# A change to a kernel

A Trainium2 kernel in Tile for eight cores. Each change is traced through the code before it is run; then its result is given, and at the end why.

## The inputs

From the reference program:

~~~python
D_MODEL = 1024
BATCH = 1
SEQ = 512
DEPTH = 2
N_META = 16
D_CONV = D_MODEL
CONV_WIDTH = 31
D_RWKV = D_MODEL
HEAD_SIZE = 64
N_RWKV_HEADS = D_RWKV // HEAD_SIZE
RANK_W = 64
RANK_A = 64
RANK_G = 128
D_FF = 2816
LN_EPS = 1e-5
GN_EPS = 64e-5
ALPHA = (2 * DEPTH) ** 0.25
BETA = (8 * DEPTH) ** -0.25
RWKV_COLS = 3 * D_RWKV + RANK_W + RANK_A + RANK_G
N_IN = 2 * D_CONV + RWKV_COLS + 2 * D_MODEL
kernel_name = "hybrid_conformer_rwkv7_macaron_deepnorm"
_drawn_inputs = setup_float32
def setup_float32(seed: int = 0) -> dict:
    key = jax.random.key(0)
    ks = iter(jax.random.split(key, 40))
    nrm = lambda shape, s: jax.random.normal(next(ks), shape, jnp.float32) * s
    gain = lambda shape: 1.0 + nrm(shape, 0.02)
    D, F, Ld = D_MODEL, D_FF, DEPTH
    return {
        "x": nrm((BATCH, SEQ, D), 1.0),
        "meta_tokens": nrm((N_META, D), 1.0),
        "ln1_g": gain((Ld, D)), "ln1_b": nrm((Ld, D), 0.02),
        "ffn1_wg": nrm((Ld, D, F), D ** -0.5),
        "ffn1_wu": nrm((Ld, D, F), D ** -0.5),
        "ffn1_wd": nrm((Ld, F, D), F ** -0.5 * BETA),
        "w_in": nrm((Ld, D, N_IN), D ** -0.5),
        "time_mix": jax.random.uniform(next(ks), (Ld, RWKV_COLS), jnp.float32),
        "conv_w": nrm((Ld, CONV_WIDTH, D_CONV), CONV_WIDTH ** -0.5),
        "conv_b": nrm((Ld, D_CONV), 0.02),
        "conv_ln_g": gain((Ld, D_CONV)), "conv_ln_b": nrm((Ld, D_CONV), 0.02),
        "conv_wo": nrm((Ld, D_CONV, D), D_CONV ** -0.5),
        "w0": jax.random.uniform(next(ks), (Ld, D_RWKV), jnp.float32, -6.0, 1.0),
        "w_up": nrm((Ld, RANK_W, D_RWKV), 0.5 * RANK_W ** -0.5),
        "a0": nrm((Ld, D_RWKV), 0.1),
        "a_up": nrm((Ld, RANK_A, D_RWKV), RANK_A ** -0.5),
        "g_up": nrm((Ld, RANK_G, D_RWKV), RANK_G ** -0.5),
        "k_k": 0.85 + nrm((Ld, D_RWKV), 0.02),
        "k_a": gain((Ld, D_RWKV)),
        "r_k": nrm((Ld, N_RWKV_HEADS, HEAD_SIZE), 0.1),
        "lnx_g": gain((Ld, D_RWKV)), "lnx_b": nrm((Ld, D_RWKV), 0.02),
        "rwkv_wo": nrm((Ld, D_RWKV, D), D_RWKV ** -0.5),
        "w_out": nrm((Ld, D, D), D ** -0.5 * BETA),
        "ln2_g": gain((Ld, D)), "ln2_b": nrm((Ld, D), 0.02),
        "ffn2_wg": nrm((Ld, D, F), D ** -0.5),
        "ffn2_wu": nrm((Ld, D, F), D ** -0.5),
        "ffn2_wd": nrm((Ld, F, D), F ** -0.5 * BETA),
        "ln3_g": gain((Ld, D)), "ln3_b": nrm((Ld, D), 0.02),
    }
def setup_float32(seed=0):
    import zlib
    import numpy as np
    out = dict(_drawn_inputs(seed))
    spreads = {}
    factors = {'conv_b': 8.0,
     'conv_ln_g': 8.0,
     'conv_ln_b': 8.0,
     'w_up': 8.0,
     'a0': 8.0,
     'k_k': 8.0,
     'k_a': 8.0,
     'lnx_g': 8.0,
     'lnx_b': 8.0}
    for name, (base, spread) in spreads.items():
        noise = np.random.default_rng([zlib.crc32(name.encode()), seed]).standard_normal(out[name].shape)
        drawn = base * np.exp(spread * noise) if base else spread * noise
        out[name] = __import__('jax').numpy.asarray(drawn.astype(out[name].dtype))
    for name, factor in factors.items():
        out[name] = (out[name] * factor).astype(out[name].dtype)
    return out
def setup_inputs():
    return {k: jnp.asarray(v).astype(jnp.bfloat16) for k, v in setup_float32(0).items()}
~~~

## The kernel

This version passes the check below. Parts that the changes do not touch are left out, as marked.

~~~python
import math
import ml_dtypes
import numpy as np
import concourse.bass as bass
from concourse import mybir
AF = mybir.ActivationFunctionType
ALU = mybir.AluOpType
BF = mybir.dt.bfloat16
F32 = mybir.dt.float32
I32 = mybir.dt.int32
G8 = [list(range(8))]
AX = ("core_a", "core_b", "hbm")
P = 128
D = 1024
KT = 8
FS = 352
NTOK = 528
META = 16
C = 88
PIECES = [(0, 264), (264, 264)]
ALPHA = 4.0 ** 0.25
LN_EPS = 1e-5
GN_EPS = 64e-5
MT = [(0, 128), (128, 128), (256, 96)]
NBUF = {"f": 18, "b": 25}
PUMP_US = 2.0
LEVELS = [1, 2, 4, 8, 16, 32, 64]
LDK = -0.5 * math.exp(-0.5)
def input_shard_spec():
    s = {}
    for f in ("ffn1", "ffn2"):
        s[f + "_wg"] = (None, None, AX)
        s[f + "_wu"] = (None, None, AX)
        s[f + "_wd"] = (None, AX, None)
    for nm in ("w0", "a0", "k_k", "k_a", "lnx_g", "lnx_b", "conv_b"):
        s[nm] = (None, AX)
    s["r_k"] = (None, AX, None)
    for nm in ("conv_w", "w_up", "a_up", "g_up"):
        s[nm] = (None, None, AX)
    return s
def _consts():
    cols = []
    off = {}
    def add(name, a):
        b = np.zeros((P, a.shape[1]), np.float32)
        b[: a.shape[0]] = a
        off[name] = (sum(x.shape[1] for x in cols), a.shape[1])
        cols.append(b)
    eye = np.eye(P)
    bd = np.kron(np.eye(2), np.ones((64, 64)))
# ... lines 51 to 66 left out
    add("eye4", np.tile(np.eye(32), (4, 1)))
# ... lines 68 to 71 left out
def kernel(tc, ins, outs):
    nc = tc.nc
    V, S, T_, GP, SY = nc.vector, nc.scalar, nc.tensor, nc.gpsimd, nc.sync
    ctab, coff = _consts()
    NCST = ctab.shape[1]
    cdram = nc.inline_tensor(ctab.astype(ml_dtypes.bfloat16), name="ctab")
    from contextlib import ExitStack
    with ExitStack() as es:
        cp = es.enter_context(tc.sbuf_pool(name="cst", bufs=1))
# ... lines 81 to 83 left out
        def sb(shape, dt, tag, bufs=2):
            return sp.tile(shape, dt, name=tag, tag=tag, bufs=NBUF.get(tag, bufs))
        def big(rows, cols):
            return sp.tile([P, 2112], BF, name="big", tag="big", bufs=4)[:rows, :cols]
        def ps(dt=F32):
            return pp.tile([P, 512 if dt == F32 else 1024], dt, name="ps", tag="ps", bufs=8)
        pend = []
        def last_pe():
            pe = [i for i in nc.all_instructions() if "Mat" in type(i).__name__]
            return pe[-1] if pe else None
        def pump(k=1):
            for _ in range(k):
                if pend:
                    pend.pop(0)[1](last_pe())
        def flush(key):
            while any(q[0] == key for q in pend):
                pump()
        class Interleave:
            def __init__(self):
                self.th = []
                self.ev = {}
                self.eng = {}
                self.seen = 0
                self.work = 0.0
            def add(self, gen, ready=0.0):
                self.th.append([ready, len(self.th), gen, None])
            def cost(self):
                ins_ = list(nc.all_instructions())
                new, self.seen = ins_[self.seen :], len(ins_)
                c = {}
                for i in new:
                    e = i.engine
                    if not len(i.outs) or "DMA" in type(i).__name__:
                        continue
                    try:
                        n = math.prod(q[1] for q in list(i.outs[0].ap)[1:])
                    except Exception:
                        continue
                    if e == mybir.EngineType.PE:
                        t = max(0.028, n * 0.00052)
                    elif e == mybir.EngineType.DVE:
                        t = 0.07 + n * 0.00104
                    elif e == mybir.EngineType.Activation:
                        t = 0.1 + n * 0.0008
                    else:
                        t = 0.1 + n * 0.002
                    c[e] = c.get(e, 0) + t
                return c
            def run(self):
                E = mybir.EngineType
                self.cost()
                while self.th:
                    live = [t for t in self.th if t[3] is None or t[3] in self.ev]
                    for t in live:
                        if t[3] is not None:
                            t[0] = max(t[0], self.ev[t[3]])
                            t[3] = None
                    t = min(live, key=lambda t: (t[0], t[1]))
                    self.now = t
                    try:
                        y = next(t[2])
                    except StopIteration:
                        y = None
                        self.th.remove(t)
                    c = self.cost()
                    e = t[0]
                    pe = c.get(E.PE, 0)
                    if E.PE in c:
                        e = max(e, self.eng.get(E.PE, 0)) + c.pop(E.PE)
                        self.eng[E.PE] = e
                    end = e
                    for g, w in c.items():
                        x = max(e, self.eng.get(g, 0)) + w
                        self.eng[g] = x
                        end = max(end, x)
                    t[0] = end + 0.25
                    if isinstance(y, tuple):
                        t[3] = y
                    elif y is not None:
                        t[0] += y
                    self.work += pe
                    if self.work > PUMP_US:
                        pump()
                        self.work = min(self.work - PUMP_US, PUMP_US)
            def post(self, key):
                self.ev[key] = self.now[0]
        IL = Interleave()
        spid = SY.partition_id()
        gpid = GP.partition_id()
        vpid = V.partition_id()
        cst = cp.tile([P, NCST], BF, name="cst")
        xin = wp.tile([P, 4, D], BF, name="xin", tag="o_w_out", bufs=1)
        xme = big(META, D)
        vrA = cp.tile([P, P], BF, name="vrA")
        vrB = cp.tile([32, P], BF, name="vrB")
        vrC = cp.tile([62, P], BF, name="vrC")
        def K(name, rows=P):
            o, w = coff[name]
            return cst[:rows, o : o + w]
        def dma(out, in_, eng=None, after=None):
            i = (eng or SY).dma_start(out=out, in_=in_)
            if after is not None:
                tc.add_manual_dep(
                    i.ins, after.name,
                    mybir.DependencyInfo(mybir.DependencyClass.Sync, mybir.DependencyReason.DATA),
                    reason="throttle",
                )
            return i
        dma(xme, ins["meta_tokens"][:, :])
        for j in range(4):
            dma(xin[:, j, :], ins["x"][0, j * P : (j + 1) * P, :])
            if j == 0:
                dma(cst[:], cdram[:, :])
        def later(key, out, in_):
            pend.append((key, lambda after: dma(out, in_, after=after)))
        def load_ffn(l, f):
            key = "ffn%d%s" % (l, f)
            alt = (l, f) == (1, "ffn1")
            gu = wp.tile([P, 2, KT, FS], BF, name="gu", tag="o_conv_wo" if alt else "gu", bufs=1)
            wg, wu = gu[:, 0], gu[:, 1]
            wd = wp.tile([P, 3, D], BF, name="wd", tag="o_rwkv_wo" if alt else "wd", bufs=1)
            for hf in range(2):
                for w, nm in ((wg, "_wg"), (wu, "_wu")):
                    k0 = 4 * hf
                    later(key, w[:, k0 : k0 + 4], ins[f + nm][l, k0 * P : (k0 + 4) * P].rearrange("(k p) f -> p k f", p=P))
            later(key, wd[:, 0:2, :], ins[f + "_wd"][l, 0:256].rearrange("(k p) f -> p k f", p=P))
            later(key, wd[:96, 2, :], ins[f + "_wd"][l, 256:352])
            ffnw[l, 0 if f == "ffn1" else 1] = (wg, wu, wd, key)
        SEC = [3072, 2048, 4096, 0, 1024, 5376, 6400]
        def load_mix(l):
            key = "mix%d" % l
            wi = wp.tile([P, 7, KT, P], BF, name="wi", tag="wi", bufs=1)
            wl = wp.tile([P, KT, 256], BF, name="wl", tag="wl", bufs=1)
            wup = wp.tile([P, P], BF, name="wup", tag="wup", bufs=1)
            gup = wp.tile([P, P], BF, name="gup", tag="gup", bufs=1)
            later(key, wl[:], ins["w_in"][l, :, 5120:5376].rearrange("(k p) f -> p k f", p=P))
            later(key, wup[0:64, :], ins["w_up"][l])
            later(key, wup[64:128, :], ins["a_up"][l])
            later(key, gup[:], ins["g_up"][l])
            for s, o in enumerate(SEC):
                later(key, wi[:, s], ins["w_in"][l, :, bass.ds(spid * P + o, P)].rearrange("(k p) f -> p k f", p=P))
            mixw[l] = (wi, wl, wup, gup, key)
        def load_out(l):
            key = "out%d" % l
            r = []
            for nm in ("conv_wo", "rwkv_wo", "w_out"):
                w = wp.tile([P, KT, D], BF, name="o_" + nm, tag="o_" + nm, bufs=1)
                v = ins[nm][l].rearrange("(k p) f -> p k f", p=P)
                for q in range(4):
                    later(key, w[:, 2 * q : 2 * q + 2, :], v[:, 2 * q : 2 * q + 2, :])
                r.append(w)
            outw[l] = (*r, key)
# ... lines 236 to 252 left out
        h0T = wp.tile([P, KT, NTOK], BF, name="h0T", tag="o_rwkv_wo", bufs=1)
        def tr_in(src, rows, col):
            pt = ps(BF)
            for k in range(KT):
                T_.transpose(pt[:, k * P : k * P + rows], src[:rows, k * P : (k + 1) * P], K("ident")[:rows, :rows])
            v = pt[:].rearrange("p (k t) -> p k t", k=KT)[:, :, :rows]
            return v, h0T[:, :, col : col + rows]
# ... lines 260 to 267 left out
        vA = cp.tile([P, P], F32, name="vA")
        vB = cp.tile([P, 32], F32, name="vB")
        vC = cp.tile([P, 2, 4, 8], BF, name="vC")
        vD = cp.tile([P, 32], F32, name="vD")
        bdr = [cp.tile([P, P], BF, name="bdr%d" % l) for l in range(2)]
        wcv = [cp.tile([P, 32, 32], BF, name="wcv%d" % l) for l in range(2)]
        def vecA(v, l):
            return vA[:, v * 16 + l * 8 : v * 16 + l * 8 + 8]
        NB = {n: j for j, n in enumerate(("w0", "a0", "k_k", "k_a", "r_k", "lnx_g", "lnx_b", "conv_b"))}
        def vecB(nm, l):
            j = 2 * NB[nm] + l
            return vB[:, j : j + 1]
        def vectors():
            pt = ps(BF)
            T_.transpose(pt[:, 0:P], vrA[:], K("ident"))
            V.tensor_copy(vA[:], pt[:, 0:P])
            pt = ps(BF)
            T_.transpose(pt[:, 0:32], vrB[:], K("ident")[:32, :32])
            V.tensor_copy(vB[:], pt[:, 0:32])
            V.tensor_scalar(vD[:, 0:4], vB[:, 0:4], scalar1=0.5, scalar2=None, op0=ALU.mult)
            V.tensor_scalar(vD[:, 4:6], vB[:, 6:8], scalar1=0.5, scalar2=None, op0=ALU.mult)
            V.tensor_scalar(vD[:, 6:8], vB[:, 6:8], scalar1=-0.5, scalar2=1.0, op0=ALU.mult, op1=ALU.add)
            V.tensor_scalar(vD[:, 8:10], vB[:, 4:6], scalar1=0.5, scalar2=None, op0=ALU.mult)
            V.tensor_scalar(vD[:, 10:12], vB[:, 4:6], scalar1=-1.0, scalar2=None, op0=ALU.mult)
            for l in range(2):
                V.tensor_scalar(bdr[l][:], K("bdm"), scalar1=vecB("r_k", l), scalar2=None, op0=ALU.mult)
            V.tensor_scalar(vD[:, 16:26], vB[:, 16:26], scalar1=-1.0, scalar2=1.0, op0=ALU.mult, op1=ALU.add)
            pt = ps(BF)
            T_.transpose(pt[:, 0:62], vrC[:], K("ident")[:62, :62])
            cw = cp.tile([P, 2, 32], BF, name="cw")
            V.memset(cw[:], 0.0)
            V.tensor_scalar(cw[:, :, 0:31], pt[:, 0:62].rearrange("p (l t) -> p l t", l=2), scalar1=0.5, scalar2=None, op0=ALU.mult)
            for j in range(4):
                for g in range(4):
                    GP.tensor_copy(
                        vC[32 * j : 32 * j + 32, :, g, :],
                        cw[32 * g : 32 * g + 32, :, :].rearrange("p l (q j) -> p l q j", j=4)[:, :, :, j],
                    )
            for l in range(2):
                GP.tensor_tensor(
                    wcv[l][:],
                    K("eye4").unsqueeze(1).broadcast_to([P, 32, 32]),
                    vC[:, l].rearrange("p g q -> p (g q)").unsqueeze(2).broadcast_to([P, 32, 32]),
                    op=ALU.mult,
                )
        def rn(ap, n):
            return ap.rearrange("p (r n) -> p r n", n=n)
        def exchange(pi, out, in_, **kw):
            with tc.collective(replica_groups=G8, shared_outs=[out], sems=1, stream="p%d" % pi) as cc:
                (r,) = cc.sems
                inc = cc.remote_dma_broadcast_einops(out, in_, remote_sem=r, **kw)
                cc.wait_inc(r, inc, acquire=[out])
            yield 2.2
        def rsqrt(v, rows, N, eps, tag):
            x = sb([P, N], F32, tag + "x")[:rows]
            V.tensor_scalar(x, v, scalar1=eps, scalar2=None, op0=ALU.add)
            y = sb([P, N], F32, tag + "y", 3)[:rows]
            V.tensor_scalar(y.bitcast(I32), x.bitcast(I32), scalar1=-0.5, scalar2=1597463007.0, op0=ALU.mult, op1=ALU.add)
            a = sb([P, N], F32, tag + "a")[:rows]
            for _ in range(2):
                V.scalar_tensor_tensor(a, y, -0.5, y, op0=ALU.mult, op1=ALU.mult)
                V.tensor_tensor(a, a, x, op=ALU.mult)
                V.scalar_tensor_tensor(y, a, 1.5, y, op0=ALU.add, op1=ALU.mult)
            return y
        hs = [None] * len(PIECES)
        def norm(x, xb, n, l, gi, bi, out):
            mp = ps()
# ... lines 335 to 351 left out
        def ffn(pi, l, f, rhs):
            t0, T = PIECES[pi]
            n = T // 8
            wg, wu, wd, key = ffnw[l, f]
            flush(key)
            ff = []
            for m, (c0, M) in enumerate(MT):
                g, u = ps(), ps()
                for k in range(KT):
                    T_.matmul(g[:M, :T], lhsT=wg[:, k, c0 : c0 + M], rhs=rhs(k), start=k == 0, stop=k == KT - 1)
                yield -0.25
                for k in range(KT):
                    T_.matmul(u[:M, :T], lhsT=wu[:, k, c0 : c0 + M], rhs=rhs(k), start=k == 0, stop=k == KT - 1)
                th = sb([P, T], F32, "fth", 2)
                S.activation(th[:M], g[:M, :T], AF.Tanh, scale=0.5)
                V.scalar_tensor_tensor(th[:M], th[:M], 1.0, g[:M, :T], op0=ALU.add, op1=ALU.mult)
                fm = sb([P, T], BF, "ff%d" % m)
                V.tensor_tensor(fm[:M], th[:M], u[:M, :T], op=ALU.mult)
                ff.append(fm)
                yield
            snd = big(P, 8 * KT * n).rearrange("p (r k n) -> p r k n", r=8, k=KT)
            for o in range(KT):
                y = ps()
                for m, (c0, M) in enumerate(MT):
                    T_.matmul(y[:, :T], lhsT=wd[:M, m, o * P : (o + 1) * P], rhs=ff[m][:M], start=m == 0, stop=m == 2)
                if o % 2 == 0:
                    S.copy(snd[:, :, o, :], rn(y[:, :T], n))
                else:
                    V.tensor_copy(snd[:, :, o, :], rn(y[:, :T], n))
                yield -0.6
            rcv = big(P, 8 * KT * n).rearrange("p (r f) -> p r f", r=8)
            yield from exchange(pi, rcv, snd.rearrange("p r k n -> p r (k n)"), rearrange="R p S f -> S p R f")
            return rcv
        def ffn_norm(pi, l, f, rcv, gi, bi, lowrank=False, final=False):
            t0, T = PIECES[pi]
            n = T // 8
            sm = ps()
            for r in range(8):
                T_.matmul(sm[:, :T], lhsT=K("ident"), rhs=rcv[:, r, :], start=r == 0, stop=r == 7)
            return (yield from resid_norm(pi, l, sm, 0.25, gi, bi, lowrank, final))
        def resid_norm(pi, l, sm, scale, gi, bi, lowrank=False, final=False):
            t0, T = PIECES[pi]
            n = T // 8
            x = sb([P, KT, n], F32, "lx")
            smv = sm[:, :T].rearrange("p (k n) -> p k n", n=n)
            V.scalar_tensor_tensor(x[:], smv, scale, hs[pi][:], op0=ALU.mult, op1=ALU.add)
            xb = sb([P, KT, n], BF, "b")
            S.copy(xb[:], x[:])
            W = KT + 2 if lowrank else KT
            hb = sb([P, W, n], BF, "hb")
            yield
            yield from norm(x[:], xb, n, l, gi, bi, hb[:, 0:KT, :])
            if final:
                return hb
            h = sb([P, KT, n], F32, "hs", 3)
            GP.tensor_scalar(h[:], hb[:, 0:KT, :], scalar1=ALPHA, scalar2=0.0, op0=ALU.mult, op1=ALU.add)
            hs[pi] = h
            if lowrank:
                wl = mixw[l][1]
                lp = ps()
                for i in range(2):
                    for k in range(KT):
                        T_.matmul(lp[:, i * n : (i + 1) * n], lhsT=wl[:, k, i * P : (i + 1) * P], rhs=hb[:, k, :], start=k == 0, stop=k == KT - 1)
                S.copy(hb[:, KT:, :], lp[:, : 2 * n].rearrange("p (k n) -> p k n", n=n))
            hT = sb([P, 8, W, n], BF, "hT")
            yield from exchange(pi, hT[:].rearrange("p r k n -> p r (k n)"), hb[:].rearrange("p k n -> p (k n)"), repeat="R p f -> S p R f")
            return hT
        zprev = {}
        uprev = {}
        state = {}
        def mix_in(pi, l, hT):
            t0, T = PIECES[pi]
            n = T // 8
            nch = T // C
            wi, wl, wup, gup, key = mixw[l]
            flush(key)
            def proj(s):
                z = ps()
                for k in range(KT):
                    T_.matmul(z[:, :T], lhsT=wi[:, s, k, :], rhs=hT[:, :, k, :], start=k == 0, stop=k == KT - 1)
                return z
            def tmix(key, src, col, dt, out=None):
                zt = zprev.pop((l, key), None)
                if zt is None:
                    zt = sb([P, 1 + T], BF, "zt%s" % key, 2)
                    V.memset(zt[:, 0:1], 0.0)
                tm = vB[:, col : col + 1]
                ot = vD[:, col : col + 1]
                if len(src.shape) == 3:
                    S.activation(rn(zt[:, 1:], n), src, AF.Identity, scale=tm)
                else:
                    S.activation(zt[:, 1:], src, AF.Identity, scale=tm)
                if pi + 1 < len(PIECES):
                    zn = sb([P, 1 + PIECES[pi + 1][1]], BF, "zt%s" % key, 2)
                    S.copy(zn[:, 0:1], zt[:, T : T + 1])
                    zprev[l, key] = zn
                o = sb([P, T], dt, "f" if dt == F32 else "b")
                if len(src.shape) == 3:
                    V.scalar_tensor_tensor(rn(o[:], n), src, ot, rn(zt[:, 0:T], n), op0=ALU.mult, op1=ALU.add)
                else:
                    V.scalar_tensor_tensor(o[:], src, ot, zt[:, 0:T], op0=ALU.mult, op1=ALU.add)
                return o
            za = tmix("lw", hT[:, :, KT, :], 22 + 2 * l, BF)
            zg = tmix("lg", hT[:, :, KT + 1, :], 23 + 2 * l, BF)
            S.activation(za[0:64], za[0:64], AF.Tanh)
            S.activation(zg[:], zg[:], AF.Tanh, scale=0.5)
            GP.tensor_scalar(zg[:], zg[:], scalar1=1.0, scalar2=0.0, op0=ALU.add, op1=ALU.add)
            yield
            xw = ps()
# ... lines 461 to 478 left out
            S.activation(ta[:], xa[:, :T], AF.Tanh, scale=0.5, bias=vD[:, 2 + l : 3 + l])
            gs = sb([P, T], BF, "b")
            S.activation(gs[:], gt[:, :T], AF.Copy, scale=0.5)
            yield
            zk = proj(0)
            km = tmix("k", zk[:, :T], 16 + 3 * l + 1, F32)
            yield -0.5
            zr = proj(1)
            rm = tmix("r", zr[:, :T], 16 + 3 * l + 0, F32)
            yield -0.5
            zv = proj(2)
            vm = tmix("v", zv[:, :T], 16 + 3 * l + 2, BF)
            IL.post(("z", pi, l))
            yield
            def c3(t):
                return t[:].rearrange("p (c t) -> p c t", t=C)
            sqk = sb([P, T], BF, "b")
            S.activation(sqk[:], km[:], AF.Square, scale=vecB("k_k", l))
# ... lines 497 to 502 left out
            inv = sb([C, nch, 2], F32, "inv")
            V.tensor_scalar(inv[:], n2[:C, : 2 * nch].rearrange("p (c h) -> p c h", h=2), scalar1=1e-24, scalar2=None, op0=ALU.max)
            V.reciprocal(inv[:], inv[:])
            minv = sb([C, 2, nch, C], BF, "minv", 2)
            for h in range(2):
                GP.tensor_tensor(
                    minv[:, h],
                    K("msu", C).unsqueeze(1).broadcast_to([C, nch, C]),
# ... lines 511 to 515 left out
            yield
            at = sb([P, nch, C], BF, "b")
            V.scalar_tensor_tensor(at[:], c3(km), vD[:, 10 + l : 11 + l], ec[:, :, 0:C], op0=ALU.mult, op1=ALU.mult)
            bt = sb([P, nch, C], BF, "b")
            V.scalar_tensor_tensor(bt[:], c3(ab), vD[:, 8 + l : 9 + l], ei[:], op0=ALU.mult, op1=ALU.mult)
# ... lines 521 to 526 left out
            bo = sb([P, T], BF, "b")
            GP.tensor_tensor(bo[:], rm[:], k2[:], op=ALU.mult)
            yield -0.3
            bg = big(C, nch * 640)
            rhs_t = bg[:, : nch * 256].rearrange("p (c h d) -> p c h d", h=2, d=128)
            tok = bg[:, nch * 256 :].rearrange("p (c q d) -> p c q d", q=3, d=P)
            for c in range(nch):
                pt = ps(BF)
                for q, srct in enumerate((at[:, c, :], vm[:, c * C : (c + 1) * C], bt[:, c, :], kt[:, c, :])):
                    T_.transpose(pt[:C, q * P : (q + 1) * P], srct, K("ident"))
                S.copy(tok[:, c], pt[:C, P : 4 * P].rearrange("p (q d) -> p q d", d=P))
                V.tensor_copy(rhs_t[:, c, :, 0:64], pt[:C, 0:P].rearrange("p (h d) -> p h d", d=64))
            yield -0.8
            prods = big(C, 4 * 2 * T).rearrange("p (x h c t) -> p x h c t", x=4, h=2, t=C)
            def bmask(nm):
                return K(nm, C).unsqueeze(1).broadcast_to([C, nch, C])
            def prod(lhs, rhs, x, h):
                a = ps()
                hp = slice(64 * h, 64 * h + 64)
                for c in range(nch):
                    T_.matmul(a[:C, c * C : (c + 1) * C], lhsT=lhs[hp, c, :], rhs=rhs[hp, c, :], start=True, stop=True)
                v = a[:C, :T].rearrange("p (c t) -> p c t", t=C)
                if x == 0:
                    V.tensor_tensor(prods[:, x, h], v, minv[:, h], op=ALU.mult)
                else:
                    S.copy(prods[:, x, h], v)
            for h in range(2):
                prod(bt, at, 0, h)
            yield -1.0
            for x, (lhs, rhs) in enumerate(((kt, at), (bt, rt), (kt, rt))):
                for h in range(2):
                    prod(lhs, rhs, x + 1, h)
                yield -1.2
            nt, akt, art, arkt = (prods[:, x] for x in range(4))
            def late_masks():
                m6 = lambda nm, k: K(nm, C).unsqueeze(1).broadcast_to([C, k, C])
                v = akt.rearrange("p h c t -> p (h c) t")
                V.tensor_tensor(v, v, m6("msu", 2 * nch), op=ALU.mult)
                v = prods[:, 2:4].rearrange("p x h c t -> p (x h c) t")
                V.tensor_tensor(v, v, m6("miu", 4 * nch), op=ALU.mult)
            I = K("ident", C)[:, :C]
            I6 = I.unsqueeze(1).broadcast_to([C, 2 * nch, C])
            tt = sb([C, 2, nch, C], BF, "tt", 4)
            ttT = sb([C, 2, nch, C], BF, "ttT", 4)
            tv = lambda t: t.rearrange("p h c t -> p (h c) t")
            V.tensor_tensor(tv(ttT[:]), tv(nt), K("m1t", C).unsqueeze(1).broadcast_to([C, 2 * nch, C]), op=ALU.mult)
            V.tensor_tensor(tv(ttT[:]), tv(ttT[:]), I6, op=ALU.add)
            for h in range(2):
                a = ps(BF)
                for c in range(nch):
                    T_.transpose(a[:C, c * C : (c + 1) * C], ttT[:, h, c, :], I)
                S.copy(tt[:, h], a[:C, :T].rearrange("p (c t) -> p c t", t=C))
            yield
            for b in LEVELS[1:5]:
# ... lines 581 to 607 left out
            HC = [(h, c) for h in range(2) for c in range(nch)]
# ... lines 609 to 625 left out
            R = C - 64
# ... lines 627 to 692 left out
                st = sb([P, P], BF, "st", 5)
                V.memset(st[:], 0.0)
            for c in range(nch):
# ... lines 696 to 700 left out
                s2 = sb([P, P], BF, "st", 5)
                V.scalar_tensor_tensor(s2[:], mp[:, :P], ec[:, c, C : C + 1], tcn[:], op0=ALU.mult, op1=ALU.add)
                st = s2
                yield
            state[l] = st
            IL.post(("state", pi, l))
            yb = sb([P, T], BF, "b")
            S.copy(yb[:], yp[:, :T])
            yield
            yc = ps()
# ... lines 711 to 726 left out
            for c in range(nch):
                T_.transpose(rb[:, c * C : (c + 1) * C], rse[:, 2 * c : 2 * c + 2, :].rearrange("p h d -> p (h d)"), K("ident", C)[:, :C])
            V.tensor_tensor(ycs[:], rb[:, :T], ycs[:], op=ALU.mult)
            ysn = sb([P, T], BF, "b")
            V.tensor_tensor(ysn[:], ycs[:], bv[:], op=ALU.add)
            yr = sb([P, 8, n], BF, "yrcv")
            yield from exchange(pi, yr[:], rn(ysn[:], n), rearrange="R p S f -> S p R f")
            return yr
        def mix_conv(pi, l, hT):
            t0, T = PIECES[pi]
            n = T // 8
            wi = mixw[l][0]
            def proj(s):
                z = ps()
                for k in range(KT):
                    T_.matmul(z[:, :T], lhsT=wi[:, s, k, :], rhs=hT[:, :, k, :], start=k == 0, stop=k == KT - 1)
                return z
            snd = sb([P, 8, 3, n], BF, "cs_snd", 2)
            za = proj(3)
            yield -0.25
            zb = proj(4)
            ub = uprev.pop(l, None)
            if ub is None:
                ub = sb([P, T + 32], BF, "ub")
                V.memset(ub[:], 0.0)
            th = sb([P, T], F32, "f")
            S.activation(th[:], zb[:, :T], AF.Tanh, scale=0.5)
            V.scalar_tensor_tensor(ub[:, 30 : 30 + T], th[:], 1.0, za[:, :T], op0=ALU.add, op1=ALU.mult)
            if pi + 1 < len(PIECES):
                un = sb([P, PIECES[pi + 1][1] + 32], BF, "ub")
                V.memset(un[:, 30:], 0.0)
                V.tensor_copy(un[:, 0:30], ub[:, T : T + 30])
                uprev[l] = un
                IL.post(("u", pi, l))
            ug = sb([P, 4, T + 28], BF, "ug", 1)
            for g in range(4):
                for j in range(4):
                    o_, i_ = ug[32 * j : 32 * j + 32, g, :], ub[32 * g : 32 * g + 32, j : j + T + 28]
                    GP.tensor_copy(o_, i_)
            yield
            cv = ps()
            for q in range(8):
                for g in range(4):
                    T_.matmul(cv[32 * g : 32 * g + 32, :T], lhsT=wcv[l][:, g * 8 + q, :], rhs=ug[:, g, 4 * q : 4 * q + T], start=q == 0, stop=q == 7)
            S.activation(snd[:, :, 0, :], rn(cv[:, :T], n), AF.Identity, bias=vecB("conv_b", l))
            for j in range(2):
                yield
                z = proj(5 + j)
                S.activation(snd[:, :, 1 + j, :], rn(z[:, :T], n), AF.Tanh, scale=0.5)
            rc = sb([P, 8, 3, n], BF, "cs_rcv")
            yield from exchange(pi, rc[:].rearrange("p r k n -> p r (k n)"), snd[:].rearrange("p r k n -> p r (k n)"), rearrange="R p S f -> S p R f")
            return rc
        def outproj(w, rhs, n):
            y = ps()
            for o in range(KT):
                for k in range(KT):
                    T_.matmul(y[:, o * n : (o + 1) * n], lhsT=w[:, k, o * P : (o + 1) * P], rhs=rhs[:, k, :], start=k == 0, stop=k == KT - 1)
            return y
        def mix_own(pi, l, rc):
            t0, T = PIECES[pi]
            n = T // 8
            flush(outw[l][3])
            cwo = outw[l][0]
            pre = sb([P, KT, n], F32, "f")
            u = rc[:, :, 0, :]
            yield from norm(u, u, n, l, 6, 7, pre[:])
            th = sb([P, KT, n], F32, "f")
            S.activation(th[:], pre[:], AF.Tanh, scale=0.5)
            us = sb([P, KT, n], BF, "b")
            V.scalar_tensor_tensor(us[:], th[:], 1.0, pre[:], op0=ALU.add, op1=ALU.mult)
            yield
            yc = outproj(cwo, us, n)
            h1 = sb([P, KT, n], F32, "f")
            V.scalar_tensor_tensor(h1[:], rc[:, :, 1, :], 1.0, yc[:, :T].rearrange("p (k n) -> p k n", n=n), op0=ALU.add, op1=ALU.mult)
            return h1
        def mix_out(pi, l, rc, yr, h1):
            t0, T = PIECES[pi]
            n = T // 8
            _, rwo, wout, _ = outw[l]
            y2 = outproj(rwo, yr, n)
            h2 = sb([P, KT, n], F32, "f")
            V.scalar_tensor_tensor(h2[:], rc[:, :, 2, :], 1.0, y2[:, :T].rearrange("p (k n) -> p k n", n=n), op0=ALU.add, op1=ALU.mult)
            hm = sb([P, KT, n], BF, "b")
            V.scalar_tensor_tensor(hm[:], h1[:], 0.5, h2[:], op0=ALU.mult, op1=ALU.add)
            yield
            m = outproj(wout, hm, n)
            return (yield from resid_norm(pi, l, m, 0.5, 2, 3))
        np_ = len(PIECES)
        for pi, (t0, T) in enumerate(PIECES):
            n = T // 8
            h = sb([P, KT, n], F32, "hs", 3)
            V.tensor_scalar(h[:], h0T[:, :, bass.ds(vpid * n + t0, n)], scalar1=ALPHA, scalar2=None, op0=ALU.mult)
            hs[pi] = h
        def conv_thread(pi, l, hT, box):
            if pi > 0:
                yield ("u", pi - 1, l)
            rc = yield from mix_conv(pi, l, hT)
            h1 = yield from mix_own(pi, l, rc)
            box.append((rc, h1))
            IL.post(("conv", pi, l))
        def main(pi):
            t0, T = PIECES[pi]
            n = T // 8
            lead = pi == 0
            hT = None
            for l in range(2):
                if l == 0:
                    rhs = lambda k: h0T[:, k, t0 : t0 + T]
                else:
                    rhs = lambda k, h=hT: h[:, :, k, :]
                rcv = yield from ffn(pi, l, 0, rhs)
                if lead:
                    if l == 0:
                        vectors()
                    load_out(l)
                    load_ffn(l, "ffn2")
                hx = yield from ffn_norm(pi, l, 0, rcv, 0, 1, lowrank=True)
                box = []
                IL.add(conv_thread(pi, l, hx, box), IL.now[0] + 1.0)
                if pi > 0:
                    yield ("z", pi - 1, l)
                yr = yield from mix_in(pi, l, hx)
                yield ("conv", pi, l)
                rc, h1 = box[0]
                if lead and l == 0:
                    load_ffn(1, "ffn1")
                    load_mix(1)
                hT = yield from mix_out(pi, l, rc, yr, h1)
                rcv = yield from ffn(pi, l, 1, lambda k, h=hT: h[:, :, k, :])
                hT = yield from ffn_norm(pi, l, 1, rcv, 4, 5, final=l == 1)
            pt = ps(BF)
            for k in range(KT):
                T_.transpose(pt[:n, k * P : (k + 1) * P], hT[:, k, :], K("ident"))
            to = big(n, D)
            S.copy(to, pt[:n, :])
            al = wp.tile([n, 8, D], BF, name="al%d" % pi, tag="o_conv_wo" if pi % 2 else "o_rwkv_wo", bufs=1)
            yield from exchange(pi, al[:], to, repeat="R p f -> S p R f")
            o = outs[0][0]
            if t0 == 0:
                dma(o[0 : n - META, :], al[META:n, 0, :])
                dma(o[n - META : T - META, :].rearrange("(r p) d -> p r d", p=n), al[:, 1:8, :])
            else:
                dma(o[t0 - META : t0 - META + T, :].rearrange("(r p) d -> p r d", p=n), al[:, :, :])
        for pi in range(np_):
            IL.add(main(pi))
        with tc.manual_schedule(engines={mybir.EngineType.PE, mybir.EngineType.DVE, mybir.EngineType.Activation, mybir.EngineType.SP}):
            IL.run()
~~~

## The check

Each version is built for the chip and then run in the instruction-level simulator with its race detector on. The run must end, and the outputs must be finite and agree with the reference within bounds. A version can fail by a data race, a semaphore race, a deadlock, NaN or inf, wrong values, a read of memory that it has not written, or a refusal by the build. The simulator fills memory that was never written with NaN and refuses most reads of bytes that still belong to an earlier tile. Tile gives a tile its slot at its first write; tiles of one tag take their slots in the order in which the code first writes them, while other ready work may be reordered; a deadlock over slots is found when the kernel is built. The race detector takes semaphore waits and drains, with what follows from them, as order. Queue order serves between TensorE's matmuls and transposes, except in the row-tile case below; on another engine it does not order a compute instruction's write after an earlier compute instruction's read, whatever the distance. It also counts as data races, when nothing orders them, two engines on one PSUM bank and 32-partition quadrant, reads included; two matmuls from different row tiles of one tiling mode into one bank and quadrant; and two Pool instructions in which different Q7 cores both read or both write the same 16 partitions, the cores being counted from each operand's start partition. A wait on an engine's compute instruction covers its earlier compute instructions. Most reads of SBUF or PSUM bytes last written under another tensor's name are refused, padding included.

## Change 1, to the kernel above

~~~diff
--- before.py
+++ after.py
@@ -23,6 +23,7 @@
 GN_EPS = 64e-5
 MT = [(0, 128), (128, 128), (256, 96)]
 NBUF = {"f": 18, "b": 25}
+OBS = None
 PUMP_US = 2.0
 LEVELS = [1, 2, 4, 8, 16, 32, 64]
 LDK = -0.5 * math.exp(-0.5)
@@ -105,30 +106,61 @@
                 self.eng = {}
                 self.seen = 0
                 self.work = 0.0
-            def add(self, gen, ready=0.0):
-                self.th.append([ready, len(self.th), gen, None])
-            def cost(self):
+                self.avail = {}
+                self.link = 0.0
+                self.warm = 0.0
+            def add(self, gen, prio, ready=0.0):
+                self.th.append([ready, len(self.th), gen, None, prio])
+            def prio(self, p):
+                self.now[4] = p
+            @staticmethod
+            def tensor(a):
+                ap = getattr(a, "bass_ap", None)
+                t = getattr(ap, "tensor", None)
+                return getattr(t, "name", None)
+            def cost(self, t0=0.0):
+                E = mybir.EngineType
                 ins_ = list(nc.all_instructions())
                 new, self.seen = ins_[self.seen :], len(ins_)
-                c = {}
+                if OBS and hasattr(self, "now"):
+                    OBS(new, self.now)
+                end, pe = t0, 0.0
                 for i in new:
                     e = i.engine
-                    if not len(i.outs) or "DMA" in type(i).__name__:
+                    if not len(i.outs) or "DMA" in type(i).__name__ or e not in (E.PE, E.DVE, E.Activation, E.Pool):
                         continue
                     try:
                         n = math.prod(q[1] for q in list(i.outs[0].ap)[1:])
+                        names = [self.tensor(x) for x in i.ins]
+                        out = self.tensor(i.outs[0])
+                        small = i.outs[0].dtype == BF and not any("ps_" in (x or "") for x in names + [out])
                     except Exception:
                         continue
-                    if e == mybir.EngineType.PE:
-                        t = max(0.028, n * 0.00052)
-                    elif e == mybir.EngineType.DVE:
-                        t = 0.07 + n * 0.00104
-                    elif e == mybir.EngineType.Activation:
-                        t = 0.1 + n * 0.0008
+                    if out is None:
+                        continue
+                    st = max([self.eng.get(e, 0.0), t0 if e == E.PE else 0.0] + [self.avail[x] for x in names if x in self.avail])
+                    if e == E.PE:
+                        if st > self.eng.get(e, 0.0) + 0.5:
+                            self.warm = st + 3.0
+                        t = max(0.027, n * (0.00083 if st < self.warm or n < 96 else 0.00051))
+                        pe += t
+                    elif e == E.DVE:
+                        t = 0.07 + n * (0.0006 if small else 0.00104)
+                    elif e == E.Activation:
+                        t = 0.08 + n * 0.00083
                     else:
                         t = 0.1 + n * 0.002
-                    c[e] = c.get(e, 0) + t
-                return c
+                    fin = st + t
+                    self.eng[e] = fin
+                    self.avail[out] = fin + 0.17
+                    end = max(end, fin)
+                return end, pe
+            def arrive(self, out, in_, us):
+                self.cost(self.now[0])
+                t = max(self.avail.get(in_.tensor.name, 0.0), self.link) + us
+                self.avail[out.tensor.name] = t + 1.3
+                self.link = t
+                return t + 1.3
             def run(self):
                 E = mybir.EngineType
                 self.cost()
@@ -138,30 +170,23 @@
                         if t[3] is not None:
                             t[0] = max(t[0], self.ev[t[3]])
                             t[3] = None
-                    t = min(live, key=lambda t: (t[0], t[1]))
+                    pe = self.eng.get(E.PE, 0.0)
+                    t = min(live, key=lambda t: (max(t[0], pe + 0.2), t[4], t[1]))
                     self.now = t
                     try:
                         y = next(t[2])
                     except StopIteration:
                         y = None
                         self.th.remove(t)
-                    c = self.cost()
-                    e = t[0]
-                    pe = c.get(E.PE, 0)
-                    if E.PE in c:
-                        e = max(e, self.eng.get(E.PE, 0)) + c.pop(E.PE)
-                        self.eng[E.PE] = e
-                    end = e
-                    for g, w in c.items():
-                        x = max(e, self.eng.get(g, 0)) + w
-                        self.eng[g] = x
-                        end = max(end, x)
-                    t[0] = end + 0.25
+                    end, work = self.cost(t[0])
+                    t[0] = max(t[0], end + 0.17)
                     if isinstance(y, tuple):
                         t[3] = y
+                    elif isinstance(y, str):
+                        t[0] = self.at
                     elif y is not None:
-                        t[0] += y
-                    self.work += pe
+                        t[0] = max(t[0] + y, self.eng.get(E.PE, 0.0))
+                    self.work += work
                     if self.work > PUMP_US:
                         pump()
                         self.work = min(self.work - PUMP_US, PUMP_US)
@@ -312,12 +337,13 @@
                 )
         def rn(ap, n):
             return ap.rearrange("p (r n) -> p r n", n=n)
-        def exchange(pi, out, in_, **kw):
+        def exchange(pi, us, out, in_, **kw):
             with tc.collective(replica_groups=G8, shared_outs=[out], sems=1, stream="p%d" % pi) as cc:
                 (r,) = cc.sems
                 inc = cc.remote_dma_broadcast_einops(out, in_, remote_sem=r, **kw)
                 cc.wait_inc(r, inc, acquire=[out])
-            yield 2.2
+            IL.at = IL.arrive(out, in_, us)
+            yield "at"
         def rsqrt(v, rows, N, eps, tag):
             x = sb([P, N], F32, tag + "x")[:rows]
             V.tensor_scalar(x, v, scalar1=eps, scalar2=None, op0=ALU.add)
@@ -359,7 +385,7 @@
                 g, u = ps(), ps()
                 for k in range(KT):
                     T_.matmul(g[:M, :T], lhsT=wg[:, k, c0 : c0 + M], rhs=rhs(k), start=k == 0, stop=k == KT - 1)
-                yield -0.25
+                yield -9
                 for k in range(KT):
                     T_.matmul(u[:M, :T], lhsT=wu[:, k, c0 : c0 + M], rhs=rhs(k), start=k == 0, stop=k == KT - 1)
                 th = sb([P, T], F32, "fth", 2)
@@ -368,7 +394,7 @@
                 fm = sb([P, T], BF, "ff%d" % m)
                 V.tensor_tensor(fm[:M], th[:M], u[:M, :T], op=ALU.mult)
                 ff.append(fm)
-                yield
+                yield -9 if m < 2 else None
             snd = big(P, 8 * KT * n).rearrange("p (r k n) -> p r k n", r=8, k=KT)
             for o in range(KT):
                 y = ps()
@@ -378,9 +404,9 @@
                     S.copy(snd[:, :, o, :], rn(y[:, :T], n))
                 else:
                     V.tensor_copy(snd[:, :, o, :], rn(y[:, :T], n))
-                yield -0.6
+                yield -9
             rcv = big(P, 8 * KT * n).rearrange("p (r f) -> p r f", r=8)
-            yield from exchange(pi, rcv, snd.rearrange("p r k n -> p r (k n)"), rearrange="R p S f -> S p R f")
+            yield from exchange(pi, 1.5, rcv, snd.rearrange("p r k n -> p r (k n)"), rearrange="R p S f -> S p R f")
             return rcv
         def ffn_norm(pi, l, f, rcv, gi, bi, lowrank=False, final=False):
             t0, T = PIECES[pi]
@@ -414,7 +440,7 @@
                         T_.matmul(lp[:, i * n : (i + 1) * n], lhsT=wl[:, k, i * P : (i + 1) * P], rhs=hb[:, k, :], start=k == 0, stop=k == KT - 1)
                 S.copy(hb[:, KT:, :], lp[:, : 2 * n].rearrange("p (k n) -> p k n", n=n))
             hT = sb([P, 8, W, n], BF, "hT")
-            yield from exchange(pi, hT[:].rearrange("p r k n -> p r (k n)"), hb[:].rearrange("p k n -> p (k n)"), repeat="R p f -> S p R f")
+            yield from exchange(pi, 1.9, hT[:].rearrange("p r k n -> p r (k n)"), hb[:].rearrange("p k n -> p (k n)"), repeat="R p f -> S p R f")
             return hT
         zprev = {}
         uprev = {}
@@ -482,10 +508,10 @@
             yield
             zk = proj(0)
             km = tmix("k", zk[:, :T], 16 + 3 * l + 1, F32)
-            yield -0.5
+            yield -9
             zr = proj(1)
             rm = tmix("r", zr[:, :T], 16 + 3 * l + 0, F32)
-            yield -0.5
+            yield -9
             zv = proj(2)
             vm = tmix("v", zv[:, :T], 16 + 3 * l + 2, BF)
             IL.post(("z", pi, l))
@@ -552,11 +578,11 @@
                     S.copy(prods[:, x, h], v)
             for h in range(2):
                 prod(bt, at, 0, h)
-            yield -1.0
+            yield -9
             for x, (lhs, rhs) in enumerate(((kt, at), (bt, rt), (kt, rt))):
                 for h in range(2):
                     prod(lhs, rhs, x + 1, h)
-                yield -1.2
+                yield -9
             nt, akt, art, arkt = (prods[:, x] for x in range(4))
             def late_masks():
                 m6 = lambda nm, k: K(nm, C).unsqueeze(1).broadcast_to([C, k, C])
@@ -730,7 +756,7 @@
             ysn = sb([P, T], BF, "b")
             V.tensor_tensor(ysn[:], ycs[:], bv[:], op=ALU.add)
             yr = sb([P, 8, n], BF, "yrcv")
-            yield from exchange(pi, yr[:], rn(ysn[:], n), rearrange="R p S f -> S p R f")
+            yield from exchange(pi, 0.2, yr[:], rn(ysn[:], n), rearrange="R p S f -> S p R f")
             return yr
         def mix_conv(pi, l, hT):
             t0, T = PIECES[pi]
@@ -743,7 +769,7 @@
                 return z
             snd = sb([P, 8, 3, n], BF, "cs_snd", 2)
             za = proj(3)
-            yield -0.25
+            yield -9
             zb = proj(4)
             ub = uprev.pop(l, None)
             if ub is None:
@@ -762,8 +788,8 @@
             for g in range(4):
                 for j in range(4):
                     o_, i_ = ug[32 * j : 32 * j + 32, g, :], ub[32 * g : 32 * g + 32, j : j + T + 28]
-                    GP.tensor_copy(o_, i_)
-            yield
+                    (S.copy if j == 3 else V.tensor_copy)(o_, i_)
+                yield
             cv = ps()
             for q in range(8):
                 for g in range(4):
@@ -774,7 +800,7 @@
                 z = proj(5 + j)
                 S.activation(snd[:, :, 1 + j, :], rn(z[:, :T], n), AF.Tanh, scale=0.5)
             rc = sb([P, 8, 3, n], BF, "cs_rcv")
-            yield from exchange(pi, rc[:].rearrange("p r k n -> p r (k n)"), snd[:].rearrange("p r k n -> p r (k n)"), rearrange="R p S f -> S p R f")
+            yield from exchange(pi, 0.6, rc[:].rearrange("p r k n -> p r (k n)"), snd[:].rearrange("p r k n -> p r (k n)"), rearrange="R p S f -> S p R f")
             return rc
         def outproj(w, rhs, n):
             y = ps()
@@ -834,7 +860,9 @@
                     rhs = lambda k: h0T[:, k, t0 : t0 + T]
                 else:
                     rhs = lambda k, h=hT: h[:, :, k, :]
+                IL.prio(5 + pi)
                 rcv = yield from ffn(pi, l, 0, rhs)
+                IL.prio(pi)
                 if lead:
                     if l == 0:
                         vectors()
@@ -842,7 +870,7 @@
                     load_ffn(l, "ffn2")
                 hx = yield from ffn_norm(pi, l, 0, rcv, 0, 1, lowrank=True)
                 box = []
-                IL.add(conv_thread(pi, l, hx, box), IL.now[0] + 1.0)
+                IL.add(conv_thread(pi, l, hx, box), 3 + pi, IL.now[0] + 1.0)
                 if pi > 0:
                     yield ("z", pi - 1, l)
                 yr = yield from mix_in(pi, l, hx)
@@ -852,7 +880,9 @@
                     load_ffn(1, "ffn1")
                     load_mix(1)
                 hT = yield from mix_out(pi, l, rc, yr, h1)
+                IL.prio(5 + pi)
                 rcv = yield from ffn(pi, l, 1, lambda k, h=hT: h[:, :, k, :])
+                IL.prio(pi)
                 hT = yield from ffn_norm(pi, l, 1, rcv, 4, 5, final=l == 1)
             pt = ps(BF)
             for k in range(KT):
@@ -860,7 +890,7 @@
             to = big(n, D)
             S.copy(to, pt[:n, :])
             al = wp.tile([n, 8, D], BF, name="al%d" % pi, tag="o_conv_wo" if pi % 2 else "o_rwkv_wo", bufs=1)
-            yield from exchange(pi, al[:], to, repeat="R p f -> S p R f")
+            yield from exchange(pi, 1.5, al[:], to, repeat="R p f -> S p R f")
             o = outs[0][0]
             if t0 == 0:
                 dma(o[0 : n - META, :], al[META:n, 0, :])
@@ -868,6 +898,6 @@
             else:
                 dma(o[t0 - META : t0 - META + T, :].rearrange("(r p) d -> p r d", p=n), al[:, :, :])
         for pi in range(np_):
-            IL.add(main(pi))
+            IL.add(main(pi), pi)
         with tc.manual_schedule(engines={mybir.EngineType.PE, mybir.EngineType.DVE, mybir.EngineType.Activation, mybir.EngineType.SP}):
             IL.run()
~~~

### Trace

1. Hunks in order.
- `OBS = None`: one module name.
- `Interleave`: modelled times (`avail`, `link`, `warm`), a fifth list field for priority, new `cost`, `arrive` and `run`. It touches the order in which generators are advanced and, through `self.work`, when `pump()` emits the pending weight DMAs.
- `exchange`: a new argument `us`; yields `"at"`.
- `ffn`, `mix_in`, `mix_conv`: yields become `-9`.
- `ug` copies: `GP.tensor_copy` becomes `(S.copy if j == 3 else V.tensor_copy)`, and the `yield` moves inside the `g` loop (tag `ug`, one buffer).
- `main`: `IL.prio` around both `ffn` calls; priorities given to `IL.add`.

2. Does the Python run? `add(gen, prio, ready)` builds `[ready, len, gen, None, prio]`. Index 4 is what `prio` writes and what `min` reads. Calls: `IL.add(main(pi), pi)` and `IL.add(conv_thread(...), 3 + pi, IL.now[0] + 1.0)`; both match. `OBS and hasattr(...)` short-circuits on None. The first `cost()` in `run` needs no `now`. `arrive` runs within a step, after `self.now = t`. It needs `.tensor.name` of `out` and `in_`; the five callers give sliced or rearranged tiles, access patterns that carry `tensor`. Closed by those call forms.

3. Does each `exchange` caller pass `us`? `ffn` 1.5, `resid_norm` 1.9, `mix_in` 0.2, `mix_conv` 0.6, output 1.5. All five printed calls have it. `yield "at"` reaches `isinstance(y, str)` and sets `t[0] = self.at`. One shared `at` is safe because it is assigned immediately before that yield. The collective body, with its semaphore and `acquire=[out]`, is unaltered; the streams are still `p0` and `p1`.

4. Can `live` become empty? Waits are `("u",0,l)`, `("z",0,l)`, `("conv",pi,l)` and whatever the omitted lines wait for. The posts for the printed waits remain. `u` is posted by conv 0 before its copies, and conv 0 waits on no event first. `z` is posted by main 0 before its scan. `conv` is posted at the end of the conv thread. Closed for the printed waits.

5. Are the `ug` copies legal on the new engines? Output is `ug[32*j:32*j+32, g, :]`, 292 bf16 columns in SBUF (264+28). Input is `ub[32*g:32*g+32, j:j+292]`. First trip g=0, j=0: columns 0..291. Middle g=2, j=1: columns 1..292, partitions 64..95 to 32..63. Last g=3, j=3: columns 3..294, within the width 296. Start partitions are multiples of 32. There is one SBUF tensor input, so the two-input quadrant hazard described in the Trainium skill's VectorE page does not arise. bf16 starts at odd columns are element aligned, as the SBUF page requires.

6. Is every byte of `ub` written? Piece 0: the memset covers 0..295, then the product covers 30..293. Piece 1: `V.memset(un[:, 30:])`, then `un[:, 0:30]` is copied from `ub[:, 264:294]`. All 296 columns are covered. The ScalarE reads of DVE writes are tile accesses, which Tile guards with semaphores. For each g, j=0..3 fills partitions 0..127, so after four trips `ug` is complete before `cv`.

7. Do the three V copies and one S copy into one `ug[:, g]` clash? The destinations are disjoint in partitions, and `ug` is in SBUF, so no PSUM bank is involved. The matmuls read all four strips and follow in program order; their dependencies now lie on V and S instead of Pool.

8. Can two conv threads interleave inside the `ug` loop? `ug` has one slot. If conv 1's g=0 copy came on the DVE queue before conv 0's g=3 copy, the new `ug` would wait for the old one's release. That release would need a DVE instruction further back in the same manually ordered queue: a deadlock. Previously no yield separated the copies, so this needs timing.

9. Timing of step 8. Conv 1 exists only after main 1's `ffn_norm`. Both mains begin with priorities 5 and 6. Yields of `-9` leave t[0] at or below the PE time, so `max(t[0], pe + 0.2)` ties and priority decides: main 0's FFN is emitted first. One FFN has 48 + 24 matmuls of 264 columns, 0.13 to 0.22 us each, about 10 to 15 us. Main 1 therefore trails by roughly 10 us or more when its `hx` arrives. Conv 0 is added 1 us after main 0's `hx`, and needs two projections (about 1.1 us of PE each, warm) and four copy steps. A copy step costs three V copies of 0.07 + 292*0.0006 = 0.245 us and an S copy of 0.32 us, about 1 us.

10. Could main 0 starve conv 0 for that whole lag? Main 0 wins ties, but its plain `yield`s set t[0] to the end of its DVE or ScalarE work, leaving PE gaps. Main 1's FFN has priority 6, below conv 0's 3. Conv 1 has priority 4. An overtake would need both ready together and conv 0 held back by a DVE backlog twice. The estimate puts conv 0 through its four steps first. The exact order depends on omitted parts of `mix_in`, so a residue remains.

11. Could conv 1's first copy come after conv 0's copies but before conv 0's `cv`? DVE would then wait on that later matmul. It closes a cycle if `cv`, or PE work ahead of it, needs later DVE or ScalarE work. The same lag argues against it.

12. Is there a weight-slot cycle? `load_ffn(1,"ffn1")` reuses `o_conv_wo` and `o_rwkv_wo`, which conv thread 1's `mix_own` and main 1's layer 0 `mix_out` still read. Main 0's layer 1 matmuls must not precede that on the PE queue. Between lie main 0's residual norm, exchange, FFN, another exchange and norm, over 20 us in the model. That FFN has priority 5 while main 1's tail has priority 1, so the new order favours main 1. The SP queue may hold the DMA meanwhile, but the FFN2 loads stand ahead of it in `pend`. Closed on the estimate.

13. Other tags: `big` has four slots. Main 1's `snd`/`rcv` beside main 0's `bg`/`prods` makes four at most, and each pair is released by its own thread's emitted work. `f` 18 and `b` 25 are unchanged. Their simultaneous peak includes omitted lines and cannot be formed. Priority 0 over 1 lets main 0 drain its tiles first.

14. PSUM: `g` is written, then the thread yields, then `u` is written. One bank is held across that yield, and FFN output banks are evacuated within their step. Four threads with eight banks leave room as far as printed.

15. Arithmetic is untouched: the scan's `st` chain is still carried through `state[l]`, and copies remain bf16 to bf16. Wrong values have no source in the printed changes.

16. Weighing: no certain fault is found. The riskiest new access is conv 1's first DVE copy into the single `ug` slot, kept behind conv 0 by `IL.add(conv_thread(...), 3 + pi, ...)` and main 1's lag. Should the order slip, the first failure would be a slot deadlock at build. The forecast is a pass, with deadlock as the main alternative.

Verdict before the run: it passes the check (chance of passing: 68 in 100).

### Result

The version deadlocked.

~~~text
concourse.bass_interp.DeadlockException: Deadlock detected!
Tile ug_733 (needed by I-737, InstTensorCopy from kernel.py::791) is waiting for a slot of tag 'ug' (without tag= or offset=, a tile's tag is its name) of pool 'act' (bufs=1); all of that tag's slots are held by ug_705.
If the tiles on a line above must be live at the same time, raise bufs= for their tag or give some of them another tag.
Core 0, ins I-735, InstTensorCopy from kernel.py::791 deadlocked waiting for instruction I-734, InstTensorCopy from kernel.py::791 to start in instruction I-735
Core 0, ins I-736, InstTensorCopy from kernel.py::791 deadlocked waiting for instruction I-735, InstTensorCopy from kernel.py::791 to start in instruction I-736
Core 0, ins I-750, InstActivation from kernel.py::494 deadlocked waiting for instruction I-741, InstTensorCopy from kernel.py::791 to start in instruction I-750
Core 0, ins I-751, InstTensorScalarPtr from kernel.py::495 deadlocked waiting for instruction I-750, InstActivation from kernel.py::494 to complete in instruction I-751
Core 0, ins I-751, InstTensorScalarPtr from kernel.py::495 deadlocked waiting for instruction I-740, InstTensorCopy from kernel.py::791 to start in instruction I-751
Core 0, ins I-753, InstTensorScalarPtr from kernel.py::497 deadlocked waiting for instru
~~~

## Trying a fix

Step 8 found it; step 9's lag did not hold. I-734 to I-737 at line 791 are likely conv 1's g=0 copies, into `ug_733`. After `("u", pi, l)` is posted, conv 1 needs 18 instructions, leaving at most 9 of the 27 numbers up to 733 for conv 0's 16 copies.

~~~diff
--- before.py
+++ after.py
@@ -784,5 +784,4 @@
                 V.tensor_copy(un[:, 0:30], ub[:, T : T + 30])
                 uprev[l] = un
-                IL.post(("u", pi, l))
             ug = sb([P, 4, T + 28], BF, "ug", 1)
             for g in range(4):
@@ -795,4 +794,5 @@
                 for g in range(4):
                     T_.matmul(cv[32 * g : 32 * g + 32, :T], lhsT=wcv[l][:, g * 8 + q, :], rhs=ug[:, g, 4 * q : 4 * q + T], start=q == 0, stop=q == 7)
+            IL.post(("u", pi, l))
             S.activation(snd[:, :, 0, :], rn(cv[:, :T], n), AF.Identity, bias=vecB("conv_b", l))
             for j in range(2):
@@ -847,4 +847,6 @@
             if pi > 0:
                 yield ("u", pi - 1, l)
+            elif l > 0:
+                yield ("u", np_ - 1, l - 1)
             rc = yield from mix_conv(pi, l, hT)
             h1 = yield from mix_own(pi, l, rc)
~~~

Each conv thread now starts only after the previous one has emitted every `ug` copy and every `cv` matmul, so the single slot's release never lies behind its next writer in a queue; layer 1 waits for piece 1 of layer 0 in the same way. No space is added and the waits form a chain. The later conv 1 could expose a cycle over `wi`, or over `f`, `b` and `zt` tiles in omitted lines; a pass remains likelier. Chance of passing: 70 in 100.

The patched version passed the check.

The run confirms that the ordering deadlock is gone; the patched version was not run on a chip. The moved post closes the printed cycle and keeps the yields and the engines of the copies, but gives up overlapping conv 1's projections with conv 0's copies. The `elif l > 0` wait adds order that no run tested alone. The count of 9 assumes one numbering for tiles and instructions.

## Why change 1 failed

A slot's remaining users must not be queued behind its next tile's first write. The rule comes from the message and from `manual_schedule`, whose queues keep emission order. Before the change the post was just as early, but no `yield` split the copies, and they ran on Pool, which is absent from the `engines` set. A waiting copy of conv 1 there did not stand ahead of conv 0's `cv`, or of work on DVE and ScalarE, in their queues.

On a chip. The build stops while the instructions are being ordered, so no program exists and nothing reaches a chip.

The trace in hindsight. Step 8 described the cycle correctly; steps 9 to 11 dismissed it on estimated timing. Step 4 had already noted that `u` "is posted by conv 0 before its copies", so no printed wait closed the case.

Step 10 gave priority too much weight, and an overtake does not need both conv threads ready together. The key is `(max(t[0], pe + 0.2), t[4], t[1])`: priority breaks ties only. After a copy step, `t[0] = max(t[0], end + 0.17)`, where `end` includes DVE and ScalarE backlog. Conv thread 0 can thus sit above `pe + 0.2` and lose even to an FFN of priority 6 that yields `-9`. Step 9's lag, and its figure of about 1 us a copy step, ignored that backlog. Step 9 also misstated the start: `IL.add(main(pi), pi)` gives priorities 0 and 1, and `IL.prio(5 + pi)` runs only inside a thread's first step, so main 1's first `g` group is emitted before main 0's next step.

Step 7 saw the move off Pool but did not weigh that DVE and ScalarE belong to `manual_schedule` and Pool does not. Step 16 named the right place and failure, but called the lag a safeguard. The patched version puts an event in its place.

To carry over. When a change adds yields between the first write and last reader of a one-slot tile, or moves its writes onto manually scheduled queues, check that the next tile's first write cannot be emitted ahead of a remaining use that its queue would then hold back. An event posted after the last reader is emitted is one way to ensure it. A modelled time lag or a tie-breaking priority does not enforce that order.
